# A change to a kernel

A Trainium2 kernel in raw Bass. Each change is traced through the code before it is run; then its result is given, and at the end why.

## The inputs

From the reference program:

~~~python
D_MODEL = 1024
BATCH = 1
SEQ = 512
DEPTH = 2
N_MIXERS = 3
ROPE_THETA = 500000.0
NORM_EPS = 1e-6
BLOCK = 128
NEG_INF = -1e30
SWA_HEADS = 16
SWA_KV_HEADS = 4
SWA_HEAD_DIM = D_MODEL // SWA_HEADS
SWA_GROUP = SWA_HEADS // SWA_KV_HEADS
SWA_WINDOW = 128
SWA_ROT = SWA_HEAD_DIM // 4
RWKV_HEAD_DIM = 64
RWKV_HEADS = D_MODEL // RWKV_HEAD_DIM
RWKV_DECAY_LORA = 64
RWKV_A_LORA = 64
RWKV_GATE_LORA = 160
RWKV_GN_EPS = 64e-5
MLA_HEADS = 16
MLA_NOPE = 64
MLA_ROPE = 32
MLA_V = 64
MLA_Q_LORA = 384
MLA_KV_LORA = 256
FFN_DIM = 2816
CONV_WIDTH = 3
F32 = jnp.float32
DEPTH_2 = 1
N_MEM = 256
A_HEADS = 4
A_HEAD_DIM = 64
A_V_DIM = 2 * A_HEAD_DIM
B_GROUPS = ((128, 1), (512, 4), (2048, 16))
B_HEADS_PER_GROUP = 4
B_HEAD_DIM = 128
C_HEADS = 4
C_HEAD_DIM = 128
N_BRANCHES = 3
BRANCH_WIDTH = 512
D_FF = -(-8 * D_MODEL // (3 * 256)) * 256
Q_BLOCK = 128
EPS = 1e-6
ALIBI_MAX_BIAS = 8.0
A_QK_COLS = A_HEADS * 2 * A_HEAD_DIM
A_V_COLS = A_HEADS * A_V_DIM
D_IN = sum(IN_SIZES)
def setup_inputs(seed=0):
    out = dict(first_inputs(seed))
    for name, value in second_inputs(seed + 1).items():
        if name != "x":
            out[name + "_2"] = value
    return out
def setup_inputs(seed=0):
    import zlib
    import numpy as np
    out = dict(_drawn_inputs(seed))
    spreads = {}
    factors = {'swa_q_gain': 6.419,
     'swa_k_gain': 5.587,
     'swa_sinks': 8.0,
     'rwkv_w1': 4.434,
     'rwkv_w2': 4.402,
     'rwkv_lnx_b': 7.229,
     'norm_mix_2': 4.928,
     'b_gate_2': 8.0,
     'a_q_norm_2': 8.0,
     'a_k_norm_2': 8.0,
     'a_lambda_q2_2': 44.368,
     'a_lambda_k2_2': 200.0,
     'a_subln_2': 29.43,
     'b_q_norm_2': 8.0,
     'b_k_norm_2': 8.0,
     'mem_norm_2': 8.0,
     'c_q_norm_2': 8.0,
     'c_k_norm_2': 8.0,
     'norm_ffn_2': 5.373}
    for name, (base, spread) in spreads.items():
        noise = np.random.default_rng([zlib.crc32(name.encode()), seed]).standard_normal(out[name].shape)
        drawn = base * np.exp(spread * noise) if base else spread * noise
        out[name] = __import__('jax').numpy.asarray(drawn.astype(out[name].dtype))
    for name, factor in factors.items():
        out[name] = (out[name] * factor).astype(out[name].dtype)
    return out
~~~

## The kernel

This version passes the check below. Parts that the changes do not touch are left out, as marked.

~~~python
import math
from contextlib import ExitStack
import numpy as np
import concourse.bass as bass
from concourse import mybir
F32 = mybir.dt.float32
F32R = mybir.dt.float32r
ALU = mybir.AluOpType
ACT = mybir.ActivationFunctionType
AX = mybir.AxisListType
P = 128
T = 512
D = 1024
KT = D // P
TT = T // P
FFN = 2816
FT = FFN // P
# ... lines 18 to 21 left out
SPLITS = 3
LIN_BANKS = 2
C = 64
NC = T // C
KAPPA = math.exp(-0.5)
NEG = -1e30
# ... lines 28 to 57 left out
def constants():
# ... lines 59 to 68 left out
    for h in range(2):
        for i in range(8):
            lo, hi = 64 * h + i, 64 * h + 8 + i
            perm[hi, lo], perm[lo, hi] = -1.0, 1.0
            cos[lo] = cos[hi] = np.cos(ang[i])
            sin[lo] = sin[hi] = np.sin(ang[i])
    c["perm"], c["cos"], c["sin"] = perm, cos, sin
    q, k = p[:, None], p[None, :]
    c["band"] = np.concatenate([np.where(k >= q, 0, NEG), np.zeros((P, P)), np.where(k <= q, 0, NEG)], 1)
    half_, i, t = p[:, None] // 64, p[:, None] % 64, np.arange(64)[None, :]
    before, upto = [], []
    for q in range(2):
        d0 = half_ == q
        before.append(np.where(d0, i < t, i > t))
        upto.append(np.where(d0, i <= t, i >= t))
    after = [np.where(half_ == q, i > t, i < t) for q in range(2)]
    b16, b32 = i // 16 == t // 16, i // 32 == t // 32
    c["lane_mask"] = np.concatenate([m for q in range(2) for m in (upto[q], before[q], upto[q])], 1) * 1.0
    c["diag"] = np.concatenate([before[q] & b16 for q in range(2)], 1) * 1.0
    c["diag_t"] = np.concatenate([after[q] & b16 for q in range(2)], 1) * 1.0
    c["merge"] = np.concatenate([after[q] & m for m in (b32 & ~b16, ~b32) for q in range(2)], 1) * 1.0
    c["eye64"] = (i == t) * 1.0
    r = np.ones((P, T))
    r[:, ::64] = 0
# ... lines 93 to 106 stand in the diff
class Steps:
    def __init__(self, sem, names):
        self.sem, self.names, self.n = sem, list(names), 0
        self.index = {n: i for i, n in enumerate(self.names)}
# ... lines 111 to 116 left out
def program(nc, x_in, mem_in, w_in, vec_in, row_in, const_in, small_in, x_spill, out):
    with ExitStack() as ctx:
        build(nc, ctx, x_in, mem_in, w_in, vec_in, row_in, const_in, small_in, x_spill, out)
def build(nc, ctx, x_in, mem_in, w_in, vec_in, row_in, const_in, small_in, x_spill, out):
# ... lines 121 to 134 left out
    def at(off, *dims):
        n = int(np.prod(dims))
        assert off + n <= TOTAL, off + n
        v = arena[:, off:off + n]
        if len(dims) == 1:
            return v
        if len(dims) == 2:
            return v.rearrange("p (a b) -> p a b", a=dims[0])
        return v.rearrange("p (a b c) -> p a b c", a=dims[0], b=dims[1])
# ... lines 144 to 180 left out
    psum = [banks[:, 512 * i:512 * i + 512] for i in range(8)]
# ... lines 182 to 185 left out
    mxc, denc = tiny[:, 40:52], tiny[:, 52:64]
# ... lines 187 to 216 left out
    copied = sem("copied")
# ... lines 218 to 220 left out
    def bank_of(t):
        return psum[bank_index(t)]
    def wait_bank(pe, t):
        before = [u for u in range(max(0, t - 2 * LIN_BANKS), t) if bank_index(u) == bank_index(t)]
# ... lines 225 to 237 left out
    def split_low(pool, w):
# ... lines 239 to 242 left out
        hi, lo = wsplit[w % SPLITS]
        pool.tensor_tensor(lo[:, 0:n], ring[w % RING][:, 0:n], hi[:, 0:n].bitcast(F32), ALU.subtract).then_inc(w_low, 1)
    units = {}
    def unit_list():
        out_ = []
        def add(ph, **k):
            k["u"] = len(out_)
            out_.append(k)
            units.setdefault(ph, []).append(k)
# ... lines 252 to 261 stand in the diff
                add("c", G=G, first=True, last=True, h=h, qb=qb, lo=0, n=MT, g=0, c=0)
                G += 1
# ... lines 264 to 270 stand in the diff
    M.nsq = at(NORM, 2, 512)
    M.nacc, M.nrs = at(NORM + 1024, 512), at(NORM + 1536, 512)
    o = BASE + 2 * KT * T
    M.score = at(o, NBUF, 512); o += NBUF * 512
    M.q = at(o, KT, T); o += KT * T
# ... lines 276 to 282 left out
    M.rs = at(o, 2, 512); o += 1024
# ... lines 284 to 294 left out
    F.rs = at(o, 512); o += 512
    assert o <= NORM, o
    F.acc = at(NORM, 4, 512)
    B = Mem()
    o = BASE + 2 * KT * T
    B.score = at(o, NBUF, 512)
    B.oT = pair(o, 4, T); o += NBUF * 512
    B.sq = at(o, 2, 512); o += 1024
    B.stmp = at(o, 2, 512); o += 1024
    B.mix = at(o, KT, T); o += KT * T
    B.gs = at(o, 2, 512); o += 1024
    B.tmp = at(o, 512); o += 512
    B.O4 = at(o, TT, 512); o += TT * 512
    B.aq = at(o, 4, T)
    B.ak = at(o + 2048, 4, T)
    B.av = at(o + 4096, TT, 512)
    B.biasA = at(o + 6144, 4, 896)
    B.tA = at(o + 9728, 128)
    B.dist = at(o + 9856, 896)
    assert o + 9856 + 896 <= NORM, o
# ... lines 315 to 321 stand in the diff
    B.mem = at(o + 4096, KT, N_MEM)
    B.memn = pair(o + 6144, KT, N_MEM)
    B.mixed = pair(o, KT, T)
    B.pts = at(NORM, 2, 512)
    B.rs = at(NORM + 1024, 2, 512)
# ... lines 327 to 330 left out
    for name, n in [("swa_q", 8), ("swa_k", 4), ("a_q", 4), ("a_k", 4), ("a_o", 4)] + \
            [(f"b_{w}{h}", 3) for h in range(4) for w in "qk"] + [("c_k", 4), ("c_q", 4)]:
        hn[name] = nh
        nh += n
    HN_SQ, HN_ST, HN_RS, HN_Q, HN_PERM, HN_OUT = (sem(n) for n in (
        "hn_squared", "hn_summed", "hn_rsqrt", "hn_scaled", "rope_permuted", "rope_done"))
    for name, h0 in hn.items():
        for i, t in enumerate(tiles_of.get(name, [])):
            release[t] = (HN_Q, h0 + i + 1)
# ... lines 340 to 367 left out
    for L in range(3):
        for n, t in enumerate(tiles_of[f"up{L}"]):
            release[t] = (up_scaled, 44 * L + n + 1)
    gate_done, mix_done = sem("gate_done"), sem("mix_done")
    for b in range(3):
        for n, t in enumerate(tiles_of[f"mix{b}"]):
# ... lines 374 to 377 left out
    NGAIN = {"tok0": ("norm_tok", 0), "tok1": ("norm_tok", 8), "ch0": ("norm_ch", 0), "ch1": ("norm_ch", 8),
# ... lines 379 to 383 left out
    kp_full = sem("kp_full")
    TURN0 = {"a_o": 0, "b_o": 4, "c_o": 8}
    OUT_BANK = {"a_o": 5, "b_o": 2, "c_o": 2}
    x_saved, x_back = sem("x_saved"), sem("x_back")
# ... lines 388 to 393 stand in the diff
    SW_S, SW_M, SW_N, SW_P, SW_R, SW_L, SW_PT, SW_C, SW_O = (sem(n) for n in (
        "swa_scores", "swa_max", "swa_neg_max", "swa_probs", "swa_norm", "swa_scaled", "swa_turned", "swa_copied", "swa_out"))
    DA_S, DA_M, DA_N, DA_P, DA_R, DA_L, DA_PT, DA_C, DA_V, DA_D = (sem(n) for n in (
        "diff_scores", "diff_max", "diff_neg_max", "diff_probs", "diff_factor", "diff_joined", "diff_turned", "diff_copied",
# ... lines 398 to 400 left out
    PAIRS = [(i, qb, max(0, qb - 1), min(TT - 1, qb + 1) - max(0, qb - 1) + 1) for i in range(8) for qb in range(TT)]
    DIFFS = [(h, qb) for h in range(4) for qb in range(TT)]
    two_of = lambda v, s: v[:, 2 * s:2 * s + 2]
    bias_ready = sem("bias_ready")
# ... lines 405 to 418 left out
    def act_split(act, name, i, src, dst):
        s0, source, v0 = SG[name]
        if source is not None:
            act.wait_ge(source, v0 + i + 1)
        act.activation(dst[0], src((s0 + i) % 2), ACT.Copy).then_inc(act_high, 1)
    def dve_split(dve, name, i, src, dst):
        s0 = SG[name][0]
        dve.wait_ge(act_high, s0 + i + 1)
        dve.tensor_tensor(dst[1], src((s0 + i) % 2), dst[0].bitcast(F32), ALU.subtract).then_inc(act_low, 1)
# ... lines 428 to 434 left out
        def link(ins):
            n[0] += 1
            ins.then_inc(s, 1)
            eng.wait_ge(s, n[0])
# ... lines 439 to 472 left out
    R.U = [at(o + 256 * i, 2, 2, C) for i in range(2)]; o += 512
# ... lines 474 to 477 left out
    R.X = at(o, 2, C); o += P
# ... lines 479 to 495 left out
    G = [tmp[11], rn]
# ... lines 497 to 499 left out
    N_KP = 1
# ... lines 501 to 522 left out
    PI, PJ, PX, PP = psum[0:2], psum[2:4], psum[4:6], psum[6:8]
# ... lines 524 to 532 left out
    def pe_rwkv(pe, tile, two_tiles, turn_values):
# ... lines 534 to 537 left out
        def lora(j, n, bank):
            d = int(n[2])
            src, i = (R.w1h, 0) if n[:2] == "sw" else (R.a1h, 1)
# ... lines 541 to 551 left out
        def turn_y(j, n, bank):
            od.wait(pe, j, "bp" if n == "bt" else "yn")
            for t in range(TT):
                src = R.bp[:, t * P:(t + 1) * P] if n == "bt" else R.Y[j % 2][0][:, t, :, :].rearrange("p a b -> p (a b)")
                mm = pe.transpose(bank[:, t * P:(t + 1) * P], src, ident)
            op.inc(mm, n)
        def aux(i, q):
            j, slot = i // TT, 2 * (i % TT) + q
            bank = PP[1]
# ... lines 561 to 619 left out
        def square(i, h, s):
# ... lines 621 to 623 left out
            else:
                a2.wait(pe, i, f"S{s - 1}_{h}")
                src = R.P2 if s == 2 else R.P4
# ... lines 627 to 633 left out
        def grow(i, h, s):
            u = lambda r, q: R.U[i % 2][r, h, q, :]
            if s == 2:
                d2.wait(pe, i, f"M_{h}")
                g2.wait(pe, i, f"U1_{h}")
                lhs = half_of(R.P2, h, 1)
            elif s == 3:
                d2.wait(pe, i, f"U2_{h}")
                lhs = half_of(R.P4, h, 1)
            elif s == 4:
                d2.wait(pe, i, f"U3_{h}")
                lhs = lambda r, q: R.D[r, h, q, :]
            else:
                a2.wait(pe, i, f"Q{s - 4}_{h}")
                lhs, u = half_of(R.P2, h, 1), half_of(R.P2, h, 0)
            p2.inc(product(PI[h], 0, lhs, u), f"U{s}_{h}")
        def merge(i, h, m):
# ... lines 651 to 653 left out
            d2.wait(pe, i, f"U{m + 3}_{h}")
# ... lines 655 to 678 left out
        def solve(it, q):
            c, st = it % TT, 2 * it + q
            d2.wait(pe, it, "U6_1")
            dc.wait(pe, st, "X")
# ... lines 683 to 691 left out
        def advance_state(it, q):
            c, st = it % TT, 2 * it + q
            ac.wait(pe, st, "SA")
            last = c == TT - 1 and q == 1
# ... lines 696 to 736 left out
        pe.wait_ge(kp_full, 16 * N_KP)
# ... lines 738 to 787 left out
    def act_rwkv(act, link, copy_tiles):
# ... lines 789 to 820 left out
        def sigmoid(j, n, bank):
            d = int(n[2])
            dst, bias = (sw, "w0") if n[:2] == "sw" else (sa, "a0")
# ... lines 824 to 829 left out
        def factor(j, n):
# ... lines 831 to 836 left out
            rd.wait(act, j, f"G{d}")
# ... lines 838 to 896 left out
        for i in range(ITERS + 1):
# ... lines 898 to 906 left out
            def outputs(q):
                it = i - 1
                pc.wait(act, 2 * it + q, "Y")
                for p in range(2):
                    d, ch, n = lane(it % TT, q, p)
                    o_ = act.activation(R.Y[it // TT % 2][d][hf(p), ch, :, :], both_x[hf(p), :, C:2 * C], ACT.Copy)
# ... lines 913 to 978 left out
    def pool_rwkv(pool, advance, advance_tiles, load_back):
# ... lines 980 to 1011 left out
        pool.dma_start(kp_rw, const_in[:, sum(CONST_SIZE[:2]):sum(CONST_SIZE[:3])]).then_inc(kp_full, 16)
# ... lines 1013 to 1022 left out
        pool.wait_ge(kp_full, 16 * N_KP)
# ... lines 1024 to 1055 left out
    def dve_rwkv(dve, link, move_values):
# ... lines 1057 to 1068 left out
        for i, (name, mu) in enumerate(VARIANTS):
            for kt in range(KT):
                n_ = KT * i + kt
                to = R.stmp[:, (SG["xv"][0] + n_) % 2, :]
                if i == 0:
                    normed(kt)
                    dve.wait_ge(kept_ready, kt + 1)
                    dve.scalar_tensor_tensor(to, s[:, kt, :], hmv[:, kt:kt + 1], to, ALU.mult, ALU.add).then_inc(xv_ready, 1)
                else:
# ... lines 1078 to 1080 left out
                    dve.scalar_tensor_tensor(to, s[:, kt, :], vcol("mu", 8 * mu + kt), h[:, kt, :],
                                             ALU.mult, ALU.add).then_inc(xv_ready, 1)
# ... lines 1083 to 1170 left out
        dve.wait_ge(kp_full, 16 * N_KP)
# ... lines 1172 to 1240 left out
        for i in range(ITERS + 1):
# ... lines 1242 to 1244 left out
            def add_u(s):
                for h in range(2):
                    p2.wait(dve, i, f"U{s}_{h}")
# ... lines 1248 to 1252 left out
                dc.inc(dve.tensor_tensor(R.X, both_x[:, :, 0:C], R.TK[it % 2][:, :, 2 * P + C * q:2 * P + C * q + C], ALU.add), "X")
# ... lines 1254 to 1335 left out
    def _(pe):
        def tile(t, rhs, gate=None, mid=None):
            wait_bank(pe, t)
            for p, (b0, n) in zip(pieces_of[t], cut(kts_of[t])):
                pe.wait_ge(w_low, p + 1)
                hi, lo = wsplit[p % SPLITS]
                for b in range(n):
# ... lines 1343 to 1346 left out
                    dst = bank_of(t)[:, 0:x[0].shape[-1]]
# ... lines 1348 to 1358 left out
        def two_tiles(t, rhs, gate):
# ... lines 1360 to 1363 left out
            for kt in range(KT):
# ... lines 1365 to 1367 left out
                for u, p in halves:
                    hi, lo = wsplit[p % SPLITS]
# ... lines 1370 to 1381 left out
        def rope_turn(H):
            pe.wait_ge(HN_Q, H + 1)
# ... lines 1384 to 1389 left out
        def turn_values(name, f, src):
            v0, c0 = VT[name]
            v = v0 + f
            pe.wait_ge(copied, c0 + f + 1)
            if v >= 2:
                pe.wait_ge(v_moved, v - 1)
            if f < 2 and name in ("b_v1", "b_v2", "b_v3"):
                pe.wait_ge(AT_D, units["b" + str(int(name[-1]) - 1)][-1]["G"] + 1)
# ... lines 1398 to 1400 left out
        def project(names, rhs, gate=None, first=None):
            seq = [(name, f, t, N_MEM if name in ("c_k", "c_v") else T) for name in names
                   for f, t in enumerate(tiles_of[name])]
            def small(i):
                if i == 0 and first:
                    first()
                if 1 <= i <= len(seq):
                    name, f, _, width = seq[i - 1]
# ... lines 1409 to 1415 left out
            for i, (name, f, t, _) in enumerate(seq):
# ... lines 1417 to 1419 left out
        def norm(name, width=T):
            n = NORMS.index(name)
            pe.wait_ge(N_ACC, (KT - 1) * (n + 1))
            pe.matmul(psum[7][:, 0:width], ones, M.nacc[:, 0:width], start=True, stop=False)
            pe.wait_ge(N_SQ, KT * n)
            pe.matmul(psum[7][:, 0:width], ones, M.nsq[:, (KT - 1) % 2, 0:width], start=False, stop=True).then_inc(N_ST, 1)
        def attend(ph):
            us = units[ph]
            L = LAG[ph]
            A = att(ph)
            def scores(U):
                u, q, h, c, g = U["u"], U["qb"], U["h"], U["c"], U["g"]
                if u >= 3:
                    pe.wait_ge(AT_P if ph == "c" else AT_M, u - 2)
                ks = slice(U["lo"] * P, (U["lo"] + U["n"]) * P)
# ... lines 1435 to 1442 stand in the diff
                pe.wait_ge(AT_P, u + 1)
                if u >= 2:
                    pe.wait_ge(AT_C, u - 1)
                for b in range(U["n"]):
                    mm = pe.transpose(psum[5 + u % 2][:, b * P:(b + 1) * P], A.score[:, u % NBUF, b * P:(b + 1) * P], ident)
                mm.then_inc(AT_PT, 1)
            def pv(U):
                u, h = U["u"], U["h"]
                pe.wait_ge(AT_C, u + 1)
                if U["first"] and U["G"] >= 1:
                    pe.wait_ge(AT_D, U["G"])
                for b in range(U["n"]):
# ... lines 1455 to 1462 stand in the diff
            last = {"c": "c_q"}.get(ph, f"b_k{ph[-1]}")
            pe.wait_ge(HN_Q, hn[last] + len(tiles_of[last]))
            for s in range(len(us) + L + 1):
                if s < len(us):
# ... lines 1467 to 1469 left out
                if s == L + 1:
                    v = {"c": "c_v"}.get(ph, f"b_v{ph[-1]}")
# ... lines 1472 to 1477 left out
        def attend_swa():
            pe.wait_ge(HN_OUT, hn["swa_k"] + 4)
            lin_banks_left("swa_v")
            for s in range(len(PAIRS) + 4):
                if s < len(PAIRS):
                    i, qb, lo, n = PAIRS[s]
# ... lines 1484 to 1490 left out
                if 0 <= r < len(PAIRS):
                    i, qb, lo, n = PAIRS[r]
# ... lines 1493 to 1503 left out
                if 0 <= r < len(PAIRS):
                    i, qb, lo, n = PAIRS[r]
# ... lines 1506 to 1514 left out
        def attend_diff():
            pe.wait_ge(HN_Q, hn["a_k"] + 4)
            lin_banks_left("a_v")
            for s in range(len(DIFFS) + 4):
                if s < len(DIFFS):
                    h, qb = DIFFS[s]
# ... lines 1521 to 1538 left out
                if 0 <= r < len(DIFFS):
                    h, qb = DIFFS[r]
# ... lines 1541 to 1547 left out
        def turn_out(name, src, n, after=None):
            for f in range(n):
                if f >= 2:
                    if name == "a_o":
                        pe.wait_ge(HN_Q, hn[name] + f - 1)
# ... lines 1553 to 1571 left out
        project(["swa_q", "swa_k", "swa_v"], lambda name: h_split, gate=lambda kt: wait_split(pe, "tok0", kt), first=first_norm)
# ... lines 1573 to 1613 left out
    def _(act):
        link = linker(act, act_chain)
        def advance(t):
            for p in pieces_of[t]:
                split_high(act, p + SPLITS)
        def hn_tiles(name, n, group, width=T, src=None):
            h0 = hn[name]
            s = att(name)
            for i in range(n):
                H = h0 + i
                if src is None:
                    t = tiles_of[name][i]
                    if s is M:
                        act.wait_ge(swa_normed, H + 1)
                        bank = M.u[:, H % 2, :]
                    else:
                        wait_tile(act, t)
                        bank = bank_of(t)
                else:
                    bank = src(i)
                if H >= 2:
                    act.wait_ge(HN_ST, H - 1)
                act.activation(s.sq[:, H % 2, 0:width], bank[:, 0:width], ACT.Square).then_inc(HN_SQ, 1)
                if src is None:
                    advance(t)
                act.wait_ge(HN_ST, H + 1)
                if H >= 2:
                    act.wait_ge(HN_Q, H - 1)
                r = s.rs[:, H % 2, 0:width]
                link(act.activation(r, psum[2 + H % 2][:, 0:width], ACT.Ln, bias=EPS, scale=1.0 / group))
                act.activation(r, r, ACT.Exp, bias=ZB, scale=-0.5).then_inc(HN_RS, 1)
        def copy_tiles(name, dst, func=ACT.Copy, only=None, buffers=2):
            for k, t in enumerate(tiles_of[name]):
                if only is not None and k != only:
                    continue
                wait_tile(act, t)
                if name in VT:
                    v = VT[name][0] + k
# ... lines 1652 to 1658 stand in the diff
            if name != "mem":
                act.wait_ge(x_ready, NXB[name] + j + 1)
            if j >= 2:
                act.wait_ge(N_ACC, (KT - 1) * n + j - 1)
# ... lines 1663 to 1666 left out
            act.activation(M.nsq[:, j % 2, 0:width], src[:, j, :], ACT.Square).then_inc(N_SQ, 1)
        def norm(name, width=T, dst=None, tmp=None, to=M.nrs):
            n = NORMS.index(name)
            act.wait_ge(N_ST, n + 1)
            r = to[:, 0:width]
            link(act.activation(r, psum[7][:, 0:width], ACT.Ln, bias=EPS, scale=1.0 / D))
            act.activation(r, r, ACT.Exp, bias=ZB, scale=-0.5).then_inc(N_RS, 1)
            if dst is not None:
                for j in range(KT):
                    act_split(act, name, j, lambda p: tmp[:, p, 0:width], dst[j])
        def x_high(name, j):
            g, o_ = NGAIN[name]
            act.activation(HS[j][0], xT[:, j, :], ACT.Identity, bias=ZB, scale=vcol(g, o_ + j)).then_inc(act_high, 1)
# ... lines 1680 to 1691 left out
        def attend(ph):
            us = units[ph]
            L = LAG[ph]
            A = att(ph)
            for s in range(len(us) + L + 1):
                if 0 <= s - L < len(us):
                    U = us[s - L]
# ... lines 1699 to 1707 left out
                if s < len(us) and us[s]["last"]:
                    U = us[s]
                    act.wait_ge(AT_N, U["G"] + 1)
                    nm = negm[:, U["G"] % 4:U["G"] % 4 + 1]
                    for V in [w for w in us if w["G"] == U["G"]]:
                        v, w = V["u"], V["n"] * P
                        if ph == "c":
                            if v >= NBUF:
                                act.wait_ge(AT_PT, v - NBUF + 1)
                            src = psum[2 + v % 3][:, 0:w]
                        else:
                            src = A.score[:, v % NBUF, 0:w]
                        act.activation(A.score[:, v % NBUF, 0:w], src, ACT.Exp, bias=nm,
                                       accum_out=denc[:, v % 12:v % 12 + 1]).then_inc(AT_P, 1)
        def attend_swa():
            for s in range(len(PAIRS) + 6):
# ... lines 1724 to 1733 left out
                if s < len(PAIRS):
# ... lines 1735 to 1737 left out
                    for e in range(2):
                        u = (2 * s + e) % NBUF
                        p_ = act.activation(M.score[:, u, 0:n * P], M.score[:, u, 0:n * P], ACT.Exp,
                                            bias=negm[:, 2 * (s % 2) + e:2 * (s % 2) + e + 1],
# ... lines 1742 to 1747 left out
        def attend_diff():
            for s in range(len(DIFFS) + 4):
# ... lines 1750 to 1757 left out
                if s < len(DIFFS):
                    act.wait_ge(DA_N, s + 1)
                    for e in range(2):
                        u = 2 * (s % 4) + e
                        p_ = act.activation(B.score[:, u, :], B.score[:, u, :], ACT.Exp,
                                            bias=negm[:, 2 * (s % 2) + e:2 * (s % 2) + e + 1],
                                            accum_out=denc[:, 2 * (s % 6) + e:2 * (s % 6) + e + 1])
                    p_.then_inc(DA_P, 1)
# ... lines 1766 to 1772 stand in the diff
                i, g = n // 2, n % 2
                c, m = 44 * L + n, FT * L + i
                advance(t)
                if L < 2:
# ... lines 1777 to 1779 left out
                    col = L * 132 + 44 + g * FT + i
                    act.activation(F.acc[:, c % 4, :], F.up[:, n % 2, :], ACT.Identity,
                                   bias=vcol("conv_b", L * 44 + g * FT + i), scale=vcol("conv_w", col)) \
# ... lines 1783 to 1799 left out
        act.dma_start(kc, const_in[:, 0:CONST_SIZE[0]]).then_inc(loaded, 16)
# ... lines 1801 to 1811 left out
        act.dma_start(kp_swa, const_in[:, CONST_SIZE[0]:CONST_SIZE[0] + CONST_SIZE[1]]).then_inc(rope_full, 16)
# ... lines 1813 to 1826 left out
        for i in range(2):
            act.wait_ge(sem("lam_dot"), i + 1)
            act.activation(lamt[:, i:i + 1], lamt[:, i:i + 1], ACT.Exp, bias=ZB).then_inc(sem("lam_exp"), 1)
        def values(name, width=T):
# ... lines 1831 to 1838 left out
        def o_bank(i):
            if i:
                act_split(act, "a_o", i - 1, lambda p: B.stmp[:, p, :], B.oT[i - 1])
            act.wait_ge(turned, TURN0["a_o"] + i + 1)
            return psum[OUT_BANK["a_o"] + i % 2]
        hn_tiles("a_o", 4, P, src=o_bank)
        act_split(act, "a_o", 3, lambda p: B.stmp[:, p, :], B.oT[3])
        def mix(b):
            for n, t in enumerate(tiles_of[f"mix{b}"]):
                f = n // 2
                advance(t)
                if n % 2 == 0:
                    wait_tile(act, t)
                    m = 8 * b + f
                    if m >= 2:
                        act.wait_ge(mix_done, m - 1)
                    act.activation(B.gs[:, m % 2, :], bank_of(t)[:, :], ACT.Sigmoid,
# ... lines 1856 to 1862 stand in the diff
                        act.preload_act_table_set("natural_log_exp_and_others")
                        norm("mem", N_MEM, dst=B.memn, tmp=B.stmp)
                    if b == 2 and f:
                        act_split(act, "mixed", f - 1, lambda p: B.stmp[:, p, :], B.mixed[f - 1])
            if b == 2:
                act_split(act, "mixed", KT - 1, lambda p: B.stmp[:, p, :], B.mixed[KT - 1])
            act.preload_act_table_set("natural_log_exp_and_others")
        mix(0)
        for h in range(4):
            hn_tiles(f"b_q{h}", 3, P)
            hn_tiles(f"b_k{h}", 3, P)
            values(f"b_v{h}")
            attend(f"b{h}")
        out_high("b_o", 4, B.oT)
        mix(1)
        hn_tiles("c_k", 4, P, width=N_MEM)
# ... lines 1879 to 1886 left out
    def _(pool):
        link = linker(pool, pool_chain)
        def add_square(name, j, width=T):
# ... lines 1890 to 1900 left out
            else:
                pool.wait_ge(N_ACC, i)
                pool.tensor_tensor(a, a, s, ALU.add).then_inc(N_ACC, 1)
# ... lines 1904 to 1907 left out
        def advance(*names):
            for name in names:
                advance_tiles(tiles_of[name])
# ... lines 1911 to 1918 left out
        def add_first(j):
            pool.wait_ge(x_odd if j % 2 else x_even, j // 2 + 1)
            if j == 1:
                pool.tensor_tensor(M.nacc, M.score[:, 0, :], M.score[:, 1, :], ALU.add).then_inc(N_ACC, 2)
            else:
                pool.wait_ge(N_ACC, j)
                pool.tensor_tensor(M.nacc, M.nacc, M.score[:, j, :], ALU.add).then_inc(N_ACC, 1)
# ... lines 1926 to 1935 left out
        advance("up0")
# ... lines 1937 to 1942 left out
        pool_rwkv(pool, advance, advance_tiles, load_back)
        stream_tiles("rw_o", "ch1")
        advance("up1")
        stream_tiles("down1", "mix")
        dist0 = sum(CONST_SIZE[:3])
        pool.wait_ge(act_low, SG["mix"][0] + KT)
        pool.dma_start(B.dist, const_in[:, dist0:dist0 + 896]).then_inc(kp_full, 16)
        pool.wait_ge(kp_full, 16 * (N_KP + 1))
        for h in range(4):
            pool.tensor_scalar(B.biasA[:, h, :], B.dist, -SLOPE_A[h], None, ALU.mult).then_inc(bias_ready, 1)
        advance("a_q", "a_k", "a_v")
# ... lines 1954 to 1967 stand in the diff
        for n, t in enumerate(tiles_of["mix1"]):
            for p in pieces_of[t]:
                split_low(pool, p + SPLITS)
            if n % 2 and n < KT:
                add_square("mem", n - 1, N_MEM)
                add_square("mem", n, N_MEM)
        advance("c_k", "c_v", "c_q")
        advance("mix2")
        stream_tiles("out", "ffn")
        advance("up2", "down2")
    @block.vector
    def _(dve):
        link = linker(dve, dve_chain)
        def norm(name, src=xT, dst=None, tmp=None, width=T):
            n = NORMS.index(name)
            g, o_ = NGAIN[name]
# ... lines 1984 to 1994 left out
        def swa_heads():
            tiles = tiles_of["swa_q"] + tiles_of["swa_k"]
            out_ = [M.q[:, i, :] for i in range(KT)] + [M.k[:, i, :] for i in range(4)]
            def scale(H):
                if H >= 2:
                    dve.wait_ge(HN_Q, H - 1)
                wait_tile(dve, tiles[H])
                dve.tensor_tensor(M.u[:, H % 2, :], bank_of(tiles[H]), M.nrs, ALU.mult).then_inc(swa_normed, 1)
            def rotate(H):
                dve.wait_ge(HN_Q, H + 1)
# ... lines 2005 to 2010 left out
                dve.tensor_tensor(d, d, tw, ALU.add).then_inc(HN_OUT, 1)
            def value(k):
                t = tiles_of["swa_v"][k]
                wait_tile(dve, t)
                dve.tensor_tensor(M.pts[:, (VT["swa_v"][0] + k) % 2, :], bank_of(t), M.nrs, ALU.mult).then_inc(copied, 1)
            for H in range(len(tiles)):
                scale(H)
                dve.wait_ge(HN_RS, H + 1)
                dve.scalar_tensor_tensor(M.qn[:, H % 2, :], M.u[:, H % 2, :], gq if H < KT else vcol("swa_k"), M.rs[:, H % 2, :],
                                         ALU.mult, ALU.mult).then_inc(HN_Q, 1)
# ... lines 2021 to 2025 left out
        def hn_tiles(name, n, gain, dst, width=T, src=None, after=None):
            h0 = hn[name]
            s = att(name)
            for i in range(n):
                H = h0 + i
                dve.wait_ge(HN_RS, H + 1)
# ... lines 2032 to 2039 stand in the diff
                after(n - 1)
        def move_values(name, dst, only=None):
            for f in range(len(tiles_of[name])):
                if only is not None and f != only:
                    continue
                v = VT[name][0] + f
                dve.wait_ge(v_turned, v + 1)
                d = dst(f)
# ... lines 2048 to 2054 stand in the diff
            dve.scalar_tensor_tensor(HS[j][1], xT[:, j, :], vcol(g, o_ + j), HS[j][0].bitcast(F32), ALU.mult, ALU.subtract) \
               .then_inc(act_low, 1)
        def add_x(name, scaled=None):
            for k, t in enumerate(tiles_of[name]):
                wait_tile(dve, t)
                dve.tensor_tensor(xT[:, k, :], bank_of(t)[:, :], xT[:, k, :], ALU.add).then_inc(x_ready, 1)
# ... lines 2061 to 2064 left out
        def attend(ph):
            us = units[ph]
            L = LAG[ph]
            A = att(ph)
            if ph != "c":
                dve.wait_ge(bias_ready, 4 + 3 * (int(ph[-1]) + 1))
            for s in range(len(us) + L + 2):
                r = s - L - 2
                if 0 <= r < len(us) and us[r]["last"]:
                    U = us[r]
                    u, g4, h, qb = U["u"], U["G"] % 4, U["h"], U["qb"]
                    dve.wait_ge(AT_V, u + 1)
                    d, ri = dn[:, g4:g4 + 1], rinv[:, g4:g4 + 1]
                    dc = denc[:, u % 12:u % 12 + 1]
# ... lines 2079 to 2086 stand in the diff
                    U = us[s]
                    u, w, g4 = U["u"], U["n"] * P, U["G"] % 4
                    dve.wait_ge(AT_S, u + 1)
                    mx = mxc[:, u % 12:u % 12 + 1]
                    bank = psum[2 + u % 3][:, 0:w]
                    if ph == "c":
                        dve.tensor_reduce(mx, bank, AX.X, ALU.max).then_inc(AT_M, 1)
                    else:
# ... lines 2095 to 2101 stand in the diff
                        dve.wait_ge(AT_M, u + 1)
                        nm = negm[:, g4:g4 + 1]
# ... lines 2104 to 2111 stand in the diff
                if s < len(PAIRS):
                    i, qb, lo, n = PAIRS[s]
                    o_ = (lo - qb + 1) * P
                    dve.wait_ge(SW_S, s + 1)
                    if s >= 4:
                        dve.wait_ge(SW_PT, 2 * (s - 3))
                    for e in range(2):
                        c = 2 * (s % 6) + e
                        m_ = dve.tensor_tensor_reduce(out=M.score[:, (2 * s + e) % NBUF, 0:n * P],
                                                      in0=PAIR_BANKS[s % 2][e][:, 0:n * P], in1=band[:, o_:o_ + n * P], scale=1.0,
                                                      scalar=3 * NEG, op0=ALU.add, op1=ALU.max, accum_out=mxc[:, c:c + 1])
                    m_.then_inc(SW_M, 1)
                    dve.wait_ge(SW_M, s + 1)
                    nm, sink = two_of(negm, s % 2), nsink[:, 2 * i:2 * i + 2]
                    link(dve.scalar_tensor_tensor(nm, two_of(mxc, s % 6), -1.0, sink, ALU.mult, ALU.min))
                    dve.scalar_tensor_tensor(two_of(sinkm, s % 2), sink, -1.0, nm, ALU.mult, ALU.add).then_inc(SW_N, 1)
# ... lines 2128 to 2142 left out
        def attend_diff():
            dve.wait_ge(bias_ready, 4)
            for s in range(len(DIFFS) + 6):
                r = s - 5
                if 0 <= r < len(DIFFS):
                    h, qb = DIFFS[r]
# ... lines 2149 to 2151 left out
                if s < len(DIFFS):
                    h, qb = DIFFS[s]
                    o_ = 384 - 128 * qb
# ... lines 2155 to 2164 left out
                    dve.tensor_scalar(two_of(negm, s % 2), two_of(mxc, s % 6), -1.0, None, ALU.mult).then_inc(DA_N, 1)
                r = s - 1
                if 0 <= r < len(DIFFS):
# ... lines 2168 to 2174 left out
                    first, second = (B.score[:, 2 * (r % 4) + e, :] for e in range(2))
                    dve.scalar_tensor_tensor(first, second, dn[:, r % 4:r % 4 + 1], first, ALU.mult, ALU.add).then_inc(DA_L, 1)
        def ffn(L):
# ... lines 2178 to 2180 left out
            def taps(n):
# ... lines 2182 to 2186 left out
                dve.scalar_tensor_tensor(a[:, 0:T - 1], b[:, 1:T], vcol("conv_w", L * 132 + 88 + g * FT + i),
                                         a[:, 0:T - 1], ALU.mult, ALU.add).then_inc(conv_done, 1)
# ... lines 2189 to 2202 left out
            for n, t in enumerate(tiles):
# ... lines 2204 to 2208 left out
                dve.tensor_tensor(F.up[:, n % 2, :], bank_of(t), F.rs, ALU.mult).then_inc(up_scaled, 1)
# ... lines 2210 to 2234 left out
        dve.tensor_scalar(gb, vcol("b_q"), B_SCALE, None, ALU.mult)
        dve.tensor_scalar(gc, vcol("c_q"), B_SCALE, None, ALU.mult)
        dve.tensor_scalar(lamt[:, 2:3], vcol("a_q"), SWA_SCALE, None, ALU.mult)
        dve.tensor_scalar(omka, vec[:, VEC["k_a"]:VEC["k_a"] + 8], -1.0, 1.0, ALU.mult, ALU.add).then_inc(setup_done, 1)
# ... lines 2239 to 2250 left out
        for i in range(2):
            a = ROW_LAM + 128 * i
            dve.tensor_tensor_reduce(out=tiny[:, 128:192], in0=rows[:, a:a + 64], in1=rows[:, a + 64:a + 128], scale=1.0,
                                     scalar=0.0, op0=ALU.mult, op1=ALU.add, accum_out=lamt[:, i:i + 1]).then_inc(sem("lam_dot"), 1)
# ... lines 2255 to 2264 left out
        def mix(b):
            def low(f):
                dve_split(dve, "mixed", f, lambda p: B.stmp[:, p, :], B.mixed[f])
            for f in range(KT):
# ... lines 2269 to 2273 left out
                if b == 0:
                    dve.tensor_tensor(B.mix[:, f, :], bank_of(t)[:, :], g, ALU.mult).then_inc(mix_done, 1)
                else:
# ... lines 2277 to 2280 left out
                    dve.tensor_tensor(d, B.mix[:, f, :], B.tmp, ALU.add).then_inc(mix_done, 1)
# ... lines 2282 to 2355 left out
def _vectors(a):
    col = lambda v: np.asarray(v).reshape(-1, P).T
# ... lines 2358 to 2366 left out
    return np.ascontiguousarray(np.concatenate([parts[n] for n, _ in _VEC], axis=1))
# ... lines 2368 to 2393 left out
~~~

## The check

Each version is built for the chip and then run in the instruction-level simulator with its race detector on. The run must end, and the outputs must be finite and agree with the reference within bounds. A version can fail by a data race, a semaphore race, a deadlock, NaN or inf, wrong values, a read of memory that it has not written, or a refusal by the build. The simulator fills memory that was never written with NaN and refuses most reads of bytes that still belong to an earlier tile.

## Change 1, to the kernel above

~~~diff
--- before.py
+++ after.py
@@ -93,14 +93,18 @@
     c["reset"] = r
     j = np.arange(896)[None, :] - 384 - p[:, None]
     c["dist"] = np.abs(j) * 1.0
-    for g, r in enumerate((1, 4, 16)):
-        c[f"dist{g}"] = np.where((j % r == 0) & (np.abs(j) <= 64 * r), np.abs(j), -NEG)
+    col = np.arange(896)[None, :]
+    j = 4 * (col % P - p[:, None]) + col // P - 3
+    c["dist0"] = np.where(np.abs(j) <= 64, np.abs(j), -NEG)
+    j = 4 * (p[None, :] - p[:, None])
+    c["dist1"] = np.where(np.abs(j) <= 64 * 4, np.abs(j), -NEG)
+    c["dist2"] = np.where((j % 16 == 0) & (np.abs(j) <= 64 * 16), np.abs(j), -NEG)
     return {n: np.ascontiguousarray(a, dtype=np.float32) for n, a in c.items()}
 CONST_SETS = [["ident", "ones", "blk", "half"], ["perm", "cos", "sin", "band"],
               ["lane_mask", "diag", "diag_t", "merge", "eye64", "reset"], ["dist", "dist0", "dist1", "dist2"]]
 CONST_W = {"ident": P, "ones": P, "blk": P, "half": 2, "perm": P, "cos": T, "sin": T, "band": 3 * P,
            "lane_mask": 6 * 64, "diag": P, "diag_t": P, "merge": 2 * P, "eye64": 64, "reset": T,
-           "dist": 896, "dist0": 896, "dist1": 896, "dist2": 896}
+           "dist": 896, "dist0": 896, "dist1": P, "dist2": P}
 CONST_SIZE = [sum(CONST_W[n] for n in s) for s in CONST_SETS]
 SLOPE_A = [2.0 ** (-8.0 * (i + 1) / 4) for i in range(4)]
 SLOPE_B = [2.0 ** (-8.0 * (i + 1) / 12) for i in range(12)]
@@ -252,10 +256,8 @@
         G = 0
         for h in range(4):
             for qb in range(TT):
-                for g in range(3):
-                    r = (1, 2, 4)[g]
-                    lo, hi = max(0, qb - r), min(TT - 1, qb + r)
-                    add(f"b{h}", G=G, first=g == 0, last=g == 2, h=h, qb=qb, lo=lo, n=hi - lo + 1, g=g, c=0)
+                add(f"b{h}", G=G, first=True, last=False, h=h, qb=qb, lo=0, n=TT, g=0, c=0)
+                add(f"b{h}", G=G, first=False, last=True, h=h, qb=qb, lo=0, n=2, g=1, c=0)
                 G += 1
         for h in range(4):
             for qb in range(TT):
@@ -264,7 +266,7 @@
         return out_
     ALLU = unit_list()
     NBUF = 8
-    LAG = {"c": 2, "b0": 5, "b1": 5, "b2": 5, "b3": 5}
+    LAG = {"c": 2, "b0": 3, "b1": 3, "b2": 3, "b3": 3}
     class Mem:
         pass
     M = Mem()
@@ -315,7 +317,7 @@
     B.bq = at(o, 3, T)
     B.bk = at(o + 1536, 3, T)
     B.bv = at(o + 3072, TT, 384)
-    B.biasB = at(o + 4608, 3, 896)
+    B.biasB = [at(o + 4608, 896), at(o + 4608 + 896, 2 * P)]
     B.cq = at(o, 4, T)
     B.ck = at(o + 2048, 4, N_MEM)
     B.cv = at(o + 3072, MT, 512)
@@ -388,6 +390,10 @@
     setup_done, tiny_ready = sem("setup_done"), sem("tiny_ready")
     vec_full, rope_full = sem("vec_full"), sem("rope_full")
     x_even, x_odd = sem("x_even_squared"), sem("x_odd_squared")
+    by_class = lambda v: v.rearrange("p (m c) -> p c m", c=TT)
+    in_classes = lambda v: v.rearrange("p (c m) -> p c m", c=TT)
+    by_token = lambda v: v.rearrange("p (c m) -> p m c", c=TT)
+    in_tokens = lambda v: v.rearrange("p (m c) -> p m c", c=TT)
     AT_S, AT_M, AT_N, AT_P, AT_PT, AT_C, AT_V, AT_D = (sem(n) for n in (
         "scores_ready", "score_max", "neg_max", "probs_ready", "probs_turned", "probs_copied", "pv_done",
         "attn_out"))
@@ -1435,8 +1441,12 @@
                 qs = slice(q * P, (q + 1) * P)
                 if ph == "c":
                     lhs, rhs = B.cq[:, h, qs], B.ck[:, h, ks]
+                elif g == 0:
+                    lhs, rhs = B.bq[:, 0, qs], B.bk[:, 0, ks]
                 else:
-                    lhs, rhs = B.bq[:, g, qs], B.bk[:, g, ks]
+                    pe.matmul(psum[2 + u % 3][:, 0:P], B.bq[:, 1, qs], B.bk[:, 1, qs], start=True, stop=True)
+                    pe.matmul(psum[2 + u % 3][:, P:2 * P], B.bq[:, 2, qs], B.bk[:, 2, qs], start=True, stop=True).then_inc(AT_S, 1)
+                    return
                 pe.matmul(psum[2 + u % 3][:, 0:U["n"] * P], lhs, rhs, start=True, stop=True).then_inc(AT_S, 1)
             def turn(U):
                 u = U["u"]
@@ -1455,8 +1465,10 @@
                     kb = U["lo"] + b
                     if ph == "c":
                         v = B.cv[:, kb, h * P:(h + 1) * P]
+                    elif U["g"] == 0:
+                        v = B.bv[:, kb, 0:P]
                     else:
-                        v = B.bv[:, kb, U["g"] * P:(U["g"] + 1) * P]
+                        v = B.bv[:, U["qb"], (b + 1) * P:(b + 2) * P]
                     mm = pe.matmul(psum[7][:, 0:v.shape[-1]], A.pts[:, u % 2, b * P:(b + 1) * P], v,
                                    start=U["first"] and b == 0, stop=U["last"] and b == U["n"] - 1)
                 mm.then_inc(AT_V, 1)
@@ -1652,7 +1664,10 @@
                     if v >= buffers:
                         act.wait_ge(v_turned, v - buffers + 1)
                 d, m = dst(k)
-                act.activation(d, bank_of(t)[0:m, 0:d.shape[-1]], func).then_inc(copied, 1)
+                src = bank_of(t)[0:m, 0:d.shape[-1]]
+                if name.startswith("b_v"):
+                    d, src = in_classes(d), by_class(src)
+                act.activation(d, src, func).then_inc(copied, 1)
                 advance(t)
         def square(name, j, src, width=T):
             n = NORMS.index(name)
@@ -1766,7 +1781,11 @@
         def out_high(name, n, dst):
             for f in range(n):
                 act.wait_ge(turned, TURN0[name] + f + 1)
-                act_split(act, name, f, lambda p: psum[OUT_BANK[name] + f % 2][:, :], dst[f])
+                bank = psum[OUT_BANK[name] + f % 2]
+                if name == "b_o":
+                    act_split(act, name, f, lambda p: by_token(bank), [in_tokens(d) for d in dst[f]])
+                else:
+                    act_split(act, name, f, lambda p: bank, dst[f])
         def ffn(L):
             norm(("ch0", "ch1", "ffn")[L], to=F.rs)
             for n, t in enumerate(tiles_of[f"up{L}"]):
@@ -1856,7 +1875,7 @@
                                    bias=vcol("b_gate", b * 8 + f)).then_inc(gate_done, 1)
                     if b == 1 and f < 4:
                         if f == 0:
-                            act.wait_ge(kp_full, 16 * (N_KP + 2 + 12))
+                            act.wait_ge(kp_full, 16 * (N_KP + 2 + 8))
                         square("mem", 2 * f, B.mem, N_MEM)
                         square("mem", 2 * f + 1, B.mem, N_MEM)
                     if b == 1 and f == 6:
@@ -1954,14 +1973,13 @@
         advance("mix0")
         for h in range(4):
             pool.wait_ge(DA_D if h == 0 else AT_M, len(DIFFS) if h == 0 else units[f"b{h - 1}"][-1]["u"] + 1)
+            for b, a, n in ((0, dist0 + 896, 896), (1, dist0 + 2 * 896, 2 * P)):
+                pool.dma_start(B.biasB[b], const_in[:, a:a + n]).then_inc(kp_full, 16)
+            advance(f"b_q{h}")
+            pool.wait_ge(kp_full, 16 * (N_KP + 1 + 2 * (h + 1)))
             for g in range(3):
-                a = dist0 + 896 * (g + 1)
-                pool.dma_start(B.biasB[:, g, :], const_in[:, a:a + 896]).then_inc(kp_full, 16)
-            advance(f"b_q{h}")
-            pool.wait_ge(kp_full, 16 * (N_KP + 1 + 3 * (h + 1)))
-            for g in range(3):
-                pool.tensor_scalar(B.biasB[:, g, :], B.biasB[:, g, :], -SLOPE_B[4 * g + h], None, ALU.mult) \
-                    .then_inc(bias_ready, 1)
+                part = B.biasB[0] if g == 0 else B.biasB[1][:, (g - 1) * P:g * P]
+                pool.tensor_scalar(part, part, -SLOPE_B[4 * g + h], None, ALU.mult).then_inc(bias_ready, 1)
             advance(f"b_k{h}", f"b_v{h}")
         pool.wait_ge(AT_V, units["b3"][-1]["u"] + 1)
         pool.dma_start(B.mem, mem_in.rearrange("p (k t) -> p k t", k=KT)).then_inc(kp_full, 16)
@@ -2032,8 +2050,10 @@
                 bank = bank_of(tiles_of[name][i]) if src is None else src(i)
                 if after:
                     dve_free(dve, name, i)
-                dve.scalar_tensor_tensor(dst(i), bank[:, 0:width], gain, s.rs[:, H % 2, 0:width], ALU.mult, ALU.mult) \
-                   .then_inc(HN_Q, 1)
+                d, v, r = dst(i), bank[:, 0:width], s.rs[:, H % 2, 0:width]
+                if name.startswith("b_"):
+                    d, v, r = in_classes(d), by_class(v), by_class(r)
+                dve.scalar_tensor_tensor(d, v, gain, r, ALU.mult, ALU.mult).then_inc(HN_Q, 1)
                 if after and i:
                     after(i - 1)
             if after:
@@ -2048,7 +2068,11 @@
                 dve.tensor_copy(d, psum[6 + v % 2][:, 0:d.shape[1] * P].rearrange("p (a b) -> p a b", b=P)).then_inc(v_moved, 1)
         def out_low(name, n, dst):
             for f in range(n):
-                dve_split(dve, name, f, lambda p: psum[OUT_BANK[name] + f % 2][:, :], dst[f])
+                bank = psum[OUT_BANK[name] + f % 2]
+                if name == "b_o":
+                    dve_split(dve, name, f, lambda p: by_token(bank), [in_tokens(d) for d in dst[f]])
+                else:
+                    dve_split(dve, name, f, lambda p: bank, dst[f])
         def x_low(name, j):
             g, o_ = NGAIN[name]
             dve.wait_ge(act_high, SG[name][0] + j + 1)
@@ -2079,8 +2103,8 @@
                     if ph == "c":
                         link(dve.reciprocal(ri, dc))
                     else:
-                        a = (u - 2) % 12
-                        link(dve.tensor_reduce(d, denc[:, a:a + 3], AX.X, ALU.add))
+                        a = (u - 1) % 12
+                        link(dve.tensor_reduce(d, denc[:, a:a + 2], AX.X, ALU.add))
                         link(dve.reciprocal(ri, d))
                     dve.tensor_scalar(B.O4[:, qb, h * P:(h + 1) * P], psum[7][:, 0:P], ri, None, ALU.mult).then_inc(AT_D, 1)
                 if s < len(us):
@@ -2095,7 +2119,7 @@
                         if u >= NBUF:
                             dve.wait_ge(AT_PT, u - NBUF + 1)
                         o_ = 384 - 128 * U["qb"] + U["lo"] * P
-                        bias = B.biasB[:, U["g"], o_:o_ + w]
+                        bias = B.biasB[0][:, o_:o_ + w] if U["g"] == 0 else B.biasB[1]
                         dve.tensor_tensor_reduce(out=A.score[:, u % NBUF, 0:w], in0=bank, in1=bias, scale=1.0,
                                                  scalar=3 * NEG, op0=ALU.add, op1=ALU.max, accum_out=mx).then_inc(AT_M, 1)
                     if U["last"]:
@@ -2104,8 +2128,8 @@
                         if ph == "c":
                             dve.tensor_scalar(nm, mx, -1.0, None, ALU.mult).then_inc(AT_N, 1)
                         else:
-                            a = (u - 2) % 12
-                            dve.tensor_reduce(nm, mxc[:, a:a + 3], AX.X, ALU.max, negate=True).then_inc(AT_N, 1)
+                            a = (u - 1) % 12
+                            dve.tensor_reduce(nm, mxc[:, a:a + 2], AX.X, ALU.max, negate=True).then_inc(AT_N, 1)
         def attend_swa():
             band = kview(kp_swa, 1, "band")
             for s in range(len(PAIRS) + 7):
~~~

### Trace

**Step 1. The diff, in order.**
- constants: `dist0` is [128, 896], `dist1` and `dist2` are [128, 128]; `CONST_W` follows.
- unit_list: a head has 8 units (4 `qb` × 2), not 12.
- `LAG` for b is 3, not 5.
- `B.biasB` is two views, 896 and 256 wide.
- Four rearrange lambdas are added.
- PE `scores`: unit 2 makes two matmuls in one bank of psum[2..4]; `pv` indexes `B.bv` differently.
- ACT `copy_tiles` (b_v), DVE `hn_tiles` (b_): permuted copies.
- `out_high` and `out_low` (b_o): permuted back.
- `kp_full` counts: 2 DMAs a head, and 8 instead of 12 in ACT's wait.
- DVE `attend`: slices of `mxc`/`denc` of width 2, other bias views.

**Step 2. Does class order give the same mask?** Position c·128+m stands for token 4m+c. A query block `qb` is one class, with row p as token 4p+qb. Unit 1 has `lo=0, n=4`, so `o_ = 384 - 128*qb`. Column o_+128kb+m has `col // P - 3` = kb−qb and `col % P` = m, giving j = 4(m−p)+kb−qb, the true distance. For qb=0 the slice is 384:896, and for qb=3 it is 0:512, both inside. Group 1 needs j%4==0 and group 2 needs j%16==0, so only keys of the same class count: j=4(m−p). |j| reaches 508; `dist1` cuts at 256, and `dist2` keeps multiples of 16. The old masks and block ranges admitted the same pairs. Each row keeps j=0, so no group is empty.

**Step 3. Do the data follow that order?** `hn_tiles` writes `in_classes(d)` [128,4,128] from `by_class(v)` and `by_class(r)`: d[c·128+m] = v[4m+c]·r[4m+c]. The statistic keeps token order and is permuted with v. For b_v, ACT writes the same order into its buffer, the transposes take 128 columns at a time, and `bv[:, kb, ...]` holds class kb. The body of `values` is left out; the printed `copy_tiles` handles names in `VT`. Unit 1 reads `bv[:, kb, 0:P]` (group 0); unit 2 reads `bv[:, qb, P:2P]` and `[2P:3P]` (groups 1, 2), matching the score columns 0:128 and 128:256. Values agree.

**Step 4. The way back.** `O4[:, qb]` holds class qb. After turning, a bank has columns c·128+m. `by_token` reads [m,c], and `in_tokens` writes 4m+c, so later projections see token order. ACT and DVE use the same views for the high and low parts. `dst[0].bitcast(F32)` now meets a rearranged view, [128,128,4]; the element size does not change. The definition of `pair` is left out; `dst[0]` and `dst[1]` already index its entries, and the comprehension yields a list with the same two indices.

**Step 5. Two `start=True` matmuls in one bank.** The second clears has_written bits over the whole bank. The Trainium skill's page on PSUM states that the bits are cleared and not the data. Neither matmul is accumulated onto, so columns 0:128 survive. The increment stands on the second; the TensorE page says that matmuls complete in program order. Both operands start at partition 0 and the output is 256 fp32, half a bank.

**Step 6. Bias memory and counts.** biasB[0] is o+4608..5504, biasB[1] 5504..5760; `bv` ends at 4608. The constants sit at dist0+896 (896 wide) and dist0+1792 (256 wide), matching the set order. After the `dist` load, kp_full is 16(N_KP+1); head 0 waits for +2 more, head 3 for +8, and `mem` makes 16(N_KP+2+8), ACT's new number. Pool still increments `bias_ready` three times a head, so DVE's `4 + 3*(h+1)` holds. The reload for head h waits for AT_M of the previous head's last unit: u+1 = 8 for h=1. That follows every bias read. The multiply is issued after the wait for both DMAs, and the three parts are disjoint.

**Step 7. Max and sum slots.** u is global: b takes 0..31, c 32..47. A last unit is odd, so a=(u−1)%12 is 0,2,..,10, and a:a+2 never wraps. u=1 reads 0:2, u=13 reads 0:2, and u=31 reads 6:8. Could ACT overwrite `denc` before DVE sums it? Slot u returns at u+12; DVE sums group u at step u+5 with L=3, while ACT's exp of u+12 needs AT_N from DVE step u+12 or later. Ordered.

**Step 8. `negm` reuse.** Four groups are now only 8 units apart. Does DVE overwrite G%4 while ACT reads it? The last unit of G+4 is u+8; its DVE step waits `AT_PT >= u - NBUF + 1`, here u+1. PE's turn of u waited for AT_P u+1, both exps of G. The wait closes it exactly. In c the distance of four groups is unchanged.

**Step 9. Does lag 3 deadlock?** First trips, head 0: PE issues scores 0,1,2; DVE does max 0,1 and AT_N; ACT does exp 0,1. PE step 3: scores(3) needs AT_M 1, turn(0) needs AT_P 1. Step 4: scores(4), turn(1), pv(0) after the copy of 0. Step 5: turn(2) needs AT_P 3, from AT_N of group 1, DVE step 3; pv(1). DVE step 6: AT_V 2, then AT_D 1. PE step 6: pv(2) waits AT_D 1; DVE needs only scores up to 5 before it, issued. Its turn(3) needs AT_P 4, also available. Middle: pv(4) at PE step 8 waits AT_D 2, from DVE step 8, which needs pv(3) of PE step 7. Last: PE step 11 does pv(7), DVE step 12 gives AT_D 4. ACT's remaining lines of the copy are left out; its order of copy s−3 before exp s needs turn(s−3), which needs exp of s−3, finished by ACT step s−2. For odd s−3 that is step s−3. No cycle.

**Step 10. Score slots and shared banks.** With 8 slots, slot u returns after turn(u−8), guarded by AT_PT. psum[2+u%3] is rewritten after AT_M u−2. For a new head u=8h is even, so turns begin in psum[5], as before with 12h. psum[6] also serves turned values. Turn u0+1 waits for AT_P, hence for DVE's max in `attend`; where DVE's `move_values` stands in the main sequence is left out. The parity is unchanged. At c, u starts at 32 rather than 48, so the first score bank is psum[4]; its waits use u consistently, and AT_P ≥ 30 is met after b3.

**Step 11. Operand rules.** The new views are [128,4,128] or [128,128,4], dim 0 stepping one partition. PSUM is read, not written, by them; fp32 elements are aligned. PSUM cachelines cost speed only. Pool touches SBUF alone.

**Step 12. Weighing.** No fault follows from printed lines. The riskiest new access is the quicker reuse of `negm`, closed by DVE's `AT_PT` wait of `u - NBUF + 1`; next come the bitcast of a rearranged view and possible counts in omitted lines. The forecast is that the version passes.

Verdict before the run: it passes the check (chance of passing: 85 in 100).

### Result

The version passed the check. It also gave the right result on a Trainium2 chip.

## Why change 1 passed

A near version deadlocked:

~~~text
DeadlockException: Deadlock detected!
simulate(): machine quiescent with 8 timeline(s) still parked — deadlock:
  Core 0: ACT is stuck at I-24423 (EventSemaphore, just before kernel.py:1682): kp_full (Sem135) is 176 and must be >= 240. Everything found on this core that adds to it has run; PL I-26233 (DMACopy, kernel.py:1985) is the last in program order.
  Core 0: SP is stuck at I-757 (DMACopy, kernel.py:1334): weights_low (Sem107) is 262 and must be >= 263. PL I-26237 (TensorTensor, kernel.py:248) would add 1, but PL is stuck at it; 115 more instructions would add to it.
[cut]
~~~

From that version to this one:

~~~diff
--- before.py
+++ after.py
@@ -1876,5 +1876,5 @@
                     if b == 1 and f < 4:
                         if f == 0:
-                            act.wait_ge(kp_full, 16 * (N_KP + 2 + 12))
+                            act.wait_ge(kp_full, 16 * (N_KP + 2 + 8))
                         square("mem", 2 * f, B.mem, N_MEM)
                         square("mem", 2 * f + 1, B.mem, N_MEM)
~~~

Pool now issues two bias loads per head (`for b, a, n in ((0, dist0 + 896, 896), (1, dist0 + 2 * 896, 2 * P))`) where three stood. Each load adds 16 to `kp_full`, so every absolute count after them moves.

Recounted with `N_KP = 1`: the `kp_rw` load gives 16, `B.dist` 32, four heads of two loads 160, and `B.mem` 176. ACT's `act.wait_ge(kp_full, 16 * (N_KP + 2 + 8))` is 176, exactly the value once `B.mem` has landed. A larger constant could never be met. A smaller one could let ACT square `B.mem` before its data arrived (not run). Pool's per-head wait, `16 * (N_KP + 1 + 2 * (h + 1))`, runs from 64 to 160 and matches too.

The near version differs only in ACT's constant: `+ 12` makes 16 · 15 = 240. Its message says that `kp_full` "is 176 and must be >= 240" and that everything found that adds to it has run. The 64 missing are the four removed loads. SP is then short of `weights_low`, held by Pool's stuck TensorTensor, likely a consequence of ACT's halt; the message does not name Pool's wait.

The rule comes from the code and the message: a wait must not exceed the sum of the increments that can reach it. The chip run covers this version alone; the near one was not run there.

The trace in hindsight. The trace was right for the relevant cause. Step 6 decided it: its "`mem` makes 16(N_KP+2+8), ACT's new number" recounts to 176, the value that the near version's message prints. Its per-head counts hold as well.



Three steps leaned on left-out lines: step 3 on the body of `values`, step 9 on ACT's copy lines, step 10 on where `move_values` stands. Step 4 also lacked the definition of `pair`. The pass settles these for the simulator, and the correct result on the chip shows no harm there in the run made. Step 12 called the `negm` reuse the riskiest access; no run tests that wait by removing it, whereas the count in step 6 is the one that a run shows to be fatal when wrong.

To carry over. When a change alters how many DMAs increment a shared cumulative semaphore, re-add all increments in program order and compare the sum with every later absolute wait on it, including waits on other engines such as ACT's wait for `B.mem`.
